# A change to a kernel

A Trainium2 kernel in raw Bass. Each change is traced through the code before it is run; then its result is given, and at the end why.

## The inputs

From the reference program:

~~~python
D_MODEL = 1024
BATCH = 1
SEQ = 1024
DEPTH = 1
DEC_BATCH = 1
DEC_SEQ = 512
PAST_LEN = 128
MIX_WIDTH = D_MODEL
POOL_WIDTH = MIX_WIDTH // 2
HG_WIDTH = MIX_WIDTH - POOL_WIDTH
POOL_WINDOWS = (2, 4, 8, 16)
POOL_GROUPS = len(POOL_WINDOWS)
POOL_GROUP_DIM = POOL_WIDTH // POOL_GROUPS
HG_EXPAND = 128
HG_HEADS = HG_WIDTH // HG_EXPAND
HG_DK = HG_EXPAND
HG_DV = HG_WIDTH // HG_HEADS
CHUNK = 16
IN_COLS = POOL_WIDTH + 5 * HG_WIDTH
N_GROUPS = 4
EXPERTS_PER_GROUP = 8
N_EXPERTS = N_GROUPS * EXPERTS_PER_GROUP
TOP_K = 2
D_EXPERT = D_MODEL // 2
EXPERT_BLOCK = 128
EPS = 1e-6
kernel_name = 'hybrid_pool_hgrn2_hiermoe_encoder'
_drawn_inputs = setup_inputs
def setup_inputs(seed: int = 0) -> dict:
    key = jax.random.key(seed)
    ks = jax.random.split(key, 20)
    def nrm(k, shape, scale):
        return jax.random.normal(k, shape, jnp.float32) * scale
    return {
        'x_prompt': nrm(ks[0], (BATCH, SEQ, D_MODEL), 1.0),
        'x_sample': nrm(ks[1], (DEC_BATCH, DEC_SEQ, D_MODEL), 1.0),
        'w_in': nrm(ks[2], (DEPTH, D_MODEL, IN_COLS), D_MODEL ** -0.5),
        'w_out': nrm(ks[3], (DEPTH, MIX_WIDTH, D_MODEL), MIX_WIDTH ** -0.5),
        'pool_w': nrm(ks[4], (DEPTH, POOL_GROUPS, POOL_GROUP_DIM, POOL_GROUP_DIM), POOL_GROUP_DIM ** -0.5),
        'pool_scale': 1.0 + nrm(ks[5], (DEPTH, POOL_WIDTH), 0.02),
        'hg_lb_fwd': nrm(ks[6], (DEPTH + 1, HG_WIDTH), 0.5),
        'hg_lb_bwd': nrm(ks[7], (DEPTH + 1, HG_WIDTH), 0.5),
        'hg_norm_gain': 1.0 + nrm(ks[8], (DEPTH, HG_DV), 0.02),
        'norm_mix': 1.0 + nrm(ks[9], (DEPTH, D_MODEL), 0.02),
        'norm_ffn': 1.0 + nrm(ks[10], (DEPTH, D_MODEL), 0.02),
        'router_group_w': nrm(ks[11], (DEPTH, D_MODEL, N_GROUPS), D_MODEL ** -0.5),
        'router_group_b': nrm(ks[12], (DEPTH, N_GROUPS), 0.01),
        'router_expert_w': nrm(ks[13], (DEPTH, D_MODEL, N_EXPERTS), D_MODEL ** -0.5),
        'router_expert_b': nrm(ks[14], (DEPTH, N_EXPERTS), 0.01),
        'expert_w1': nrm(ks[15], (DEPTH, N_EXPERTS, D_MODEL, D_EXPERT), D_MODEL ** -0.5),
        'expert_w3': nrm(ks[16], (DEPTH, N_EXPERTS, D_MODEL, D_EXPERT), D_MODEL ** -0.5),
        'expert_w2': nrm(ks[17], (DEPTH, N_EXPERTS, D_EXPERT, D_MODEL), D_EXPERT ** -0.5),
        'norm_final': 1.0 + nrm(ks[18], (D_MODEL,), 0.02),
    }
def setup_inputs(seed=0):
    import zlib
    import numpy as np
    out = dict(_drawn_inputs(seed))
    spreads = {}
    factors = {'pool_scale': 8.324,
     'hg_norm_gain': 11.744,
     'router_group_b': 15.991,
     'router_expert_b': 16.537,
     'norm_final': 8.404,
     'norm_ffn': 3.816}
    for name, (base, spread) in spreads.items():
        noise = np.random.default_rng([zlib.crc32(name.encode()), seed]).standard_normal(out[name].shape)
        drawn = base * np.exp(spread * noise) if base else spread * noise
        out[name] = jnp.asarray(drawn.astype(out[name].dtype))
    for name, factor in factors.items():
        out[name] = (out[name] * factor).astype(out[name].dtype)
    return out
~~~

## The kernel

This version passes the check below. Parts that the changes do not touch are left out, as marked.

~~~python
import concourse.bass as bass
from concourse import mybir
from contextlib import ExitStack
P = 128
D = 1024
KT = D // P
T_PROMPT, T_SAMPLE = 1024, 512
T = T_PROMPT + T_SAMPLE
NT = T // P
GT = 512
NG = T // GT
BG = GT // P
HEADS = 4
SUB = 32
NSUB = P // SUB
WIDTH = 512
Q, FF, FB, OG, VAL = range(5)
SECTION_COLUMN = [1 * WIDTH, 2 * WIDTH, 3 * WIDTH, 5 * WIDTH, 4 * WIDTH]
SECTIONS = len(SECTION_COLUMN)
UNITS = SECTIONS * NG
POOLS = 4
POOL_UNITS = POOLS * NG
WINDOWS = (2, 4, 8, 16)
PAD = 8
POOL_W = T + 4 * PAD
XCH = 4
XK = KT // XCH
PARTS_OF_POOL = ((0, T_PROMPT), (T_PROMPT + 2 * PAD, T_SAMPLE))
EPS = 1e-6
FWD, BWD = 0, 1
STEPS = [(BWD, 2), (BWD, 1), (BWD, 0), (FWD, 0), (FWD, 1), (FWD, 2)]
NEW_SEQUENCE = {(BWD, 2), (BWD, 1), (FWD, 0), (FWD, 2)}
NS = len(STEPS)
BEFORE, PER_STEP = 3, 2
assert BEFORE + NS * PER_STEP == UNITS
W_LOADS = [(), (0,), (), (1,), (2,), (3, 4)]
PK = POOLS + HEADS - 2
HALF = 512
PARTS = 2 * NT
PARTS_PER_STEP = PARTS // NS
N_GROUPS, PER_GROUP = 4, 8
NE = N_GROUPS * PER_GROUP
NLOG = N_GROUPS + NE
FE = 512
FT = FE // P
MAX_BLOCKS = (2 * T + NE * (P - 1)) // P
MIN_BLOCKS = 2 * T // P
EIGHT = 8
BLOCK_COLUMNS = MAX_BLOCKS + 2
C_MIX, C_SCALE, C_GAIN, C_LB = 0, KT, KT + POOLS, KT + POOLS + 1
C_N = C_LB + 4 * HEADS
R_FFN, R_FINAL, R_BIAS = 0, D, 2 * D
R_N = 2 * D + NLOG
def pool_column(t):
    return PAD + t + (2 * PAD if t >= T_PROMPT else 0)
def static(i, value):
    return isinstance(i, int) and i == value
def trunk_program(nc, x_all, x_t, w_in, w_out, pool_w, cols, rows, edge_weights, router_w,
                  w1, w3, w2, out):
    f32, i32, u32 = mybir.dt.float32, mybir.dt.int32, mybir.dt.uint32
    ALU, ACT, AX = mybir.AluOpType, mybir.ActivationFunctionType, mybir.AxisListType
    ds = bass.ds
    def scratch(name, shape, dt=f32):
        return nc.dram_tensor(name, shape, dt, kind="Internal").ap()
# ... lines 65 to 70 left out
    def sb(stack, name, shape, dt=f32):
        return stack.enter_context(nc.sbuf_tensor(name, shape, dt))
    with always:
        def sem(name):
            return always.enter_context(nc.semaphore(name))
        bank = [always.enter_context(nc.psum_tensor(f"bank{i}", [P, 512], f32)) for i in range(8)]
# ... lines 77 to 86 left out
            def __init__(self, tensor):
                self.tensor, self.at = tensor, 0
            def take(self, *dims):
                n = 1
                for d in dims:
                    n *= d
                names = "abcd"[:len(dims)]
                flat = self.tensor[:, self.at:self.at + n]
                self.at += n
                if len(dims) == 1:
                    return flat
                return flat.rearrange(f"p ({' '.join(names)}) -> p {' '.join(names)}",
                                      **{c: d for c, d in zip(names[1:], dims[1:])})
# ... lines 100 to 119 left out
        w2t = Region(wide).take(2, FT, D)
# ... lines 121 to 137 left out
        LW = NSUB * (P + SUB)
# ... lines 139 to 173 left out
        gate_of = sb(experts, "gate_of", [P, BLOCK_COLUMNS])
        expert_of = sb(experts, "expert_of", [P, BLOCK_COLUMNS], i32)
        blocks_over = sb(experts, "blocks_over", [P, 1], i32)
        group_rank = sb(blockwise, "group_rank", [P, N_GROUPS])
        expert_rank = sb(blockwise, "expert_rank", [P, NE])
        token_id = sb(blockwise, "token_id", [P, NT])
        row_id = sb(blockwise, "row_id", [P, 1])
        lane = sb(blockwise, "lane", [P, P])
        before = sb(blockwise, "before", [P, P])
        masked = sb(blockwise, "masked", [P, NT, NE])
        pick = [sb(blockwise, f"pick{j}", [P, NT, NE]) for j in range(2)]
        work = sb(blockwise, "work", [P, NT, NE])
        slots = sb(blockwise, "slots", [P, NT, NE])
        grp = sb(blockwise, "grp", [P, NT, N_GROUPS])
        top = sb(blockwise, "top", [P, 4, NT])
        offset = sb(blockwise, "offset", [P, NT + 1, NE])
        tokens_up = sb(blockwise, "tokens_up", [P, NE], i32)
        bcount = sb(blockwise, "bcount", [P, NE])
        bend = sb(blockwise, "bend", [P, NE])
        bcmp = sb(blockwise, "bcmp", [P, NE])
        bsum = sb(blockwise, "bsum", [P, 1])
        where = sb(blockwise, "where", [P, 2, NT])
# ... lines 196 to 292 left out
        w3_loaded = [sem(f"w3_loaded{s}") for s in range(2)]
        w2_loaded = [sem(f"w2_loaded{s}") for s in range(2)]
        xgT_ready = sem("xgT_ready")
        xgT_copied = sem("xgT_copied")
# ... lines 297 to 301 left out
        hidT_copied = sem("hidT_copied")
        y_ready = sem("y_ready")
        y_copied = sem("y_copied")
        y_added = [sem(f"y_added{s}") for s in range(2)]
# ... lines 306 to 312 left out
        PROJ = bank[0:3]
        TK, TV, KV, SC, OUT = bank[3:8]
        XSUM = bank[7]
        MS = TV
        FIRST_CONSTS, CONSTS = 4, 10
        def ge(eng, s, value):
            if not isinstance(value, int) or value > 0:
                eng.wait_ge(s, value)
        class Chain:
            def __init__(self, eng, s):
                self.eng, self.sem, self.base, self.n, self.off, self.per = eng, s, 0, 0, None, 0
            def value(self):
                return self.base + self.n if self.off is None else self.off * self.per + (self.base + self.n)
            def link(self, ins):
                ins.then_inc(self.sem, 1)
                self.n += 1
                self.eng.wait_ge(self.sem, self.value())
            def start(self):
                self.base, self.n = self.base + self.n, 0
            def enter(self, off, per):
                self.start()
                self.off, self.per = off, per
            def leave(self, iterations):
                assert self.n == self.per, (self.n, self.per)
                self.base, self.n, self.off = self.base + self.per * iterations, 0, None
        def heads_loop(eng, chain, body):
            chain.start()
            body(0)
            per = chain.n
            with eng.Fori(1, HEADS - 1) as h:
                chain.enter(h - 1, per)
                body(h)
            chain.leave(HEADS - 2)
            body(HEADS - 1)
        def in_slot(h, n):
            per_head = 16 * sum(3 if STEPS[m][0] == BWD else 2 for m in range(n % 2, NS, 2))
            return h * per_head + 16 * sum(3 if STEPS[m][0] == BWD else 2 for m in range(n % 2, n + 1, 2))
        def unit_number(h, u):
            return h * UNITS + (POOL_UNITS + u)
        def by_dve(u):
            return u // NG in (Q, OG)
        def wait_left_bank(eng, h, u):
            count = sum(by_dve(v) == by_dve(u) for v in range(u + 1))
            per_head = sum(by_dve(v) == by_dve(u) for v in range(UNITS))
            eng.wait_ge(dve_units if by_dve(u) else act_units, h * per_head + (count + (POOL_UNITS if by_dve(u) else 0)))
        def blocks_loop(eng, first, used, body):
            pairs = (MIN_BLOCKS - first) // 2
            with eng.Fori(0, pairs) as i:
                for j in range(2):
                    body(2 * i + (first + j), (first + j) % 2)
            rest = first + 2 * pairs
            with eng.Fori(0, -(-(MAX_BLOCKS - rest) // EIGHT)) as k:
                with eng.If(k * EIGHT + rest < used):
                    with eng.Fori(0, EIGHT // 2) as i:
                        for j in range(2):
                            with eng.If(k * EIGHT + 2 * i + (rest + j) < used):
                                body(k * EIGHT + 2 * i + (rest + j), (first + j) % 2)
        block = always.enter_context(nc.Block())
        @block.sync
        def _(sp):
            def load_x(g):
                for c in range(XCH):
                    sp.dma_start(nT[:, c * XK:(c + 1) * XK, g * GT:(g + 1) * GT],
                                 x_t[c * XK * P:(c + 1) * XK * P, g * GT:(g + 1) * GT].rearrange("(k p) t -> p k t", p=P)
                                 ).then_inc(x_loaded[g][c], 16)
            def load_w(column, s):
                sp.dma_start(wsec[:, s, :, :].rearrange("p k n -> p (k n)"),
                             w_in[ds(column, P), :]).then_inc(w_loaded[s], 16)
            load_x(0)
            for c in range(1, POOLS):
# ... lines 383 to 395 left out
            def load_part(t):
                ge(sp, part_ready, 2 * t - 2)
                sp.dma_start(mixp[:, t % 2, :, :],
                             mix_dram[0:PK * P, t * P:(t + 1) * P].rearrange("(k p) n -> p k n", p=P)
                             ).then_inc(mixp_loaded[t % 2], 16)
                sp.dma_start(xp[:, t % 2, :], x_all[t * P:(t + 1) * P, :]).then_inc(xp_loaded[t % 2], 16)
            def load_wout(target, k0, k1, signal):
                sp.dma_start(target[:, :, :],
                             w_out[k0 * P:k1 * P, :].rearrange("(k p) n -> p k n", p=P)).then_inc(signal, 16)
            def recurrence_loads(h):
                if static(h, HEADS - 1):
                    sp.wait_ge(gemm_done, unit_number(HEADS - 1, UNITS))
                    for j in range(NG):
# ... lines 409 to 413 left out
                for n, (d, g) in enumerate(STEPS):
                    if static(h, HEADS - 1) and n >= 2:
                        load_part(2 * n - 2)
                        load_part(2 * n - 1)
                    ge(sp, kT_ready, h * NS + (n - 1))
                    for j, sec in enumerate((Q, FF + d, VAL)[:3 if d == BWD else 2]):
                        sp.dma_start(rin[:, n % 2, j, :],
                                     u_dram[ds((h * SECTIONS + sec) * P, P), g * GT:(g + 1) * GT]
                                     ).then_inc(rin_loaded[n % 2], 16)
                    if d == BWD:
                        gg = NG - 1 - g
                        ge(sp, mix_ready, h * NG + (gg + 1 - NG))
                        sp.dma_start(ogate[:, gg, :],
                                     u_dram[ds((h * SECTIONS + OG) * P, P), gg * GT:(gg + 1) * GT]
                                     ).then_inc(ogate_loaded[gg], 16)
                    for sec in (() if isinstance(h, int) and h >= HEADS - 2 else W_LOADS[n]):
# ... lines 430 to 442 left out
            def load_tile(t, s):
                sp.dma_start(mixt[:, s, :, :],
                             mix_dram[PK * P:KT * P, ds(t * P, P)].rearrange("(k p) n -> p k n", p=P)).then_inc(mixt_loaded[s], 16)
                sp.dma_start(xres[:, s, :], part_dram[ds(t * P, P), :]).then_inc(xres_loaded[s], 16)
            def store_tile(t, s):
                sp.wait_ge(xn_ready, t + 1)
                sp.dma_start(x1_dram[ds(t * P, P), :], x1t[:, s, :]).then_inc(x1_stored[s], 16)
                sp.dma_start(xn_dram[ds(t * P, P), :], xnt[:, s, :]).then_inc(xn_stored[s], 16)
            sp.wait_ge(mix_stored[0], 16 * (POOLS + HEADS))
            for s in range(3):
                sp.wait_ge(part_stored[s], 16 * (2 * BG // 3 + 1))
            load_tile(0, 0)
            load_tile(1, 1)
            for t in range(2):
                sp.wait_ge(x1_ready, 2 * t + 2)
                load_tile(t + 2, t)
                store_tile(t, t)
            for s in range(3):
                sp.wait_ge(part_stored[s], 16 * PARTS // 3)
            for g in range(1, NG):
                sp.wait_ge(mix_stored[g], 16 * (POOLS + HEADS))
            with sp.Fori(1, NT // 2 - 1) as i:
                for s in range(2):
                    sp.wait_ge(x1_ready, 4 * i + (2 * s + 2))
                    load_tile(2 * i + (s + 2), s)
                    store_tile(2 * i + s, s)
            for s in range(2):
                store_tile(NT - 2 + s, s)
            sp.wait_ge(tails_zeroed, 32)
            for s in range(2):
                sp.wait_ge(x1_stored[s], 8 * NT)
                sp.wait_ge(xn_stored[s], 8 * NT)
            sp.wait_ge(blocks_known, 1)
            used = sp.value_load(blocks_over[0:1, 0:1], min_val=0, max_val=MAX_BLOCKS - MIN_BLOCKS) + MIN_BLOCKS
            def load_expert(b, s):
                e = sp.value_load(expert_of[0:1, ds(b, 1)], min_val=0, max_val=NE - 1)
                if not isinstance(b, int):
                    sp.wait_ge(h1_ready, b - 1)
                sp.dma_start(w1t[:, s, :, :].rearrange("p k n -> p (k n)"), w1[ds(e * P, P), :]
                             ).then_inc(w1_loaded[s], 16)
                if not isinstance(b, int):
                    sp.wait_ge(h3_ready, b - 1)
                sp.dma_start(w3t[:, s, :, :].rearrange("p k n -> p (k n)"), w3[ds(e * P, P), :]
                             ).then_inc(w3_loaded[s], 16)
                if not isinstance(b, int):
                    sp.wait_ge(y_ready, 2 * b - 2)
                elif b == 0:
                    sp.wait_ge(xg_loaded[0], 16)
                sp.dma_start(w2t[:, s, :, :].rearrange("p k n -> p (k n)"), w2[ds(e * P, P), :]
                             ).then_inc(w2_loaded[s], 16)
            load_expert(0, 0)
            load_expert(1, 1)
            blocks_loop(sp, 2, used, load_expert)
            for s in range(2):
                sp.wait_ge(y_added[s], 16 * ((used + (1 - s)) >> 1))
            for i in range(NT // 2):
                sp.dma_start(final[:, 2 * i:2 * i + 2, :], x1_dram[2 * i * P:(2 * i + 2) * P, :].rearrange(
                    "(t p) d -> p t d", p=P)).then_inc(final_loaded[i], 16)
            with sp.Fori(0, NT) as t:
                sp.wait_ge(out_ready, 2 * t + 2)
                sp.dma_start(out[ds(t * P, P), :], final[:, ds(t, 1), :].rearrange("p o d -> p (o d)")
                             ).then_inc(out_stored, 16)
            sp.wait_ge(out_stored, 16 * NT)
        @block.gpsimd
        def _(pool):
            n = [0]
            def made(ins):
                ins.then_inc(consts_ready, 1)
                n[0] += 1
                pool.wait_ge(consts_ready, n[0])
            made(pool.memset(ident[:, :], 0.0))
            made(pool.affine_select(out=ident[:, :], in_=ident[:, :], compare_op=ALU.not_equal, fill=1.0,
                                    base=0, pattern=[[-1, P]], channel_multiplier=1))
            made(pool.memset(ones[:, :], 1.0))
            made(pool.memset(eps_col[:, :], EPS))
            assert n[0] == FIRST_CONSTS
            pool.wait_ge(cols_loaded, 16)
            for c in range(1, POOLS):
                pool.wait_ge(w_loaded[c], 16)
                pool.tensor_tensor(wsec[:, c, :, :], wsec[:, c, :, :],
                                   colc[:, C_MIX:C_MIX + KT].unsqueeze(2).to_broadcast([P, KT, P]),
                                   ALU.mult).then_inc(wgain_ready[c], 1)
            for c in range(POOLS):
                for lo, length in PARTS_OF_POOL:
                    pool.memset(ptok[c][:, lo:lo + PAD], 0.0).then_inc(pads_zeroed, 1)
                    pool.memset(ptok[c][:, lo + PAD + length:lo + 2 * PAD + length], 0.0).then_inc(pads_zeroed, 1)
            made(pool.memset(scan_mask[:, :], 1.0))
            made(pool.memset(scan_mask[:, :].rearrange("p (b c) -> p b c", c=P)[:, :, 0:1], 0.0))
            for d in (FWD, BWD):
                sign = 1 if d == FWD else -1
                made(pool.affine_select(out=tri[d][:, :], in_=ones[:, :], compare_op=ALU.is_ge, fill=0.0,
                                        base=0, pattern=[[sign, P]], channel_multiplier=-sign))
# ... lines 535 to 538 left out
            def store_unit(h, u):
                s, (sec, g) = u % 3, divmod(u, NG)
                wait_left_bank(pool, h, u)
                pool.dma_start(u_dram[ds((h * SECTIONS + sec) * P, P), g * GT:(g + 1) * GT],
                               ustage[:, s, :]).then_inc(u_stored[s], 16)
            def store_mix(row, g):
                pool.dma_start(mix_dram[ds(row, P), g * GT:(g + 1) * GT],
                               mixst[:, g, :]).then_inc(mix_stored[g], 16)
            for c in range(POOLS):
# ... lines 548 to 554 left out
            def store_part(v):
                t, half = divmod(v, 2)
                pool.wait_ge(part_ready, v + 1)
                pool.dma_start(part_dram[t * P:(t + 1) * P, half * HALF:(half + 1) * HALF],
                               ustage[:, v % 3, :]).then_inc(part_stored[v % 3], 16)
            def recurrence_stores(h):
                more = not static(h, HEADS - 1)
                for u in range(BEFORE if more else 0):
                    store_unit(h + 1, u)
                if not more:
                    store_part(0)
                    store_part(1)
                for n, (d, g) in enumerate(STEPS):
# ... lines 568 to 576 left out
                    if more:
                        store_unit(h + 1, BEFORE + PER_STEP * n + 1)
                    elif n + 1 < NS:
                        store_part(PARTS_PER_STEP * n + 4)
                        store_part(PARTS_PER_STEP * n + 5)
# ... lines 582 to 590 left out
            pool.iota(group_rank[:, :], pattern=[[-1, N_GROUPS]], base=N_GROUPS, channel_multiplier=0,
                      allow_small_or_imprecise_dtypes=True)
            pool.iota(expert_rank[:, :], pattern=[[-1, NE]], base=NE, channel_multiplier=0,
                      allow_small_or_imprecise_dtypes=True)
            pool.iota(token_id[:, :], pattern=[[P, NT]], base=-T, channel_multiplier=1,
# ... lines 596 to 607 left out
            for s in range(2):
                pool.wait_ge(xn_stored[s], 8 * NT)
                pool.wait_ge(x1_stored[s], 8 * NT)
            used = pool.value_load(blocks_over[0:1, 0:1], min_val=0, max_val=MAX_BLOCKS - MIN_BLOCKS) + MIN_BLOCKS
            def gather_rows(b, s):
                pool.wait_ge(gidx_ready, b + 1)
                pool.sem_inc(pool_turn, 1)
                pool.indirect_dma_start(out=xg[:, s, :], out_offset=None, in_=xn_dram[:, :],
                                        in_offset=bass.IndirectOffsetOnAxis(ap=gidx[:, s:s + 1], axis=0)
                                        ).then_inc(xg_loaded[s], 16)
            def add_outputs(b, s):
                pool.wait_ge(y_copied, 2 * b + 2)
                if not static(b, 0):
                    pool.wait_ge(y_added[1 - s], 8 * b + (8 * s))
                pool.sem_inc(pool_turn, 1)
                pool.indirect_dma_start(out=x1_dram[:, :],
                                        out_offset=bass.IndirectOffsetOnAxis(ap=sidx[:, s:s + 1], axis=0),
                                        in_=yst[:, s, :], in_offset=None, compute_op=ALU.add
                                        ).then_inc(y_added[s], 16)
# ... lines 627 to 632 left out
            def rows_in_and_out(b, s):
                gather_rows(b + 2, s)
                add_outputs(b - 1, 1 - s)
            blocks_loop(pool, 3, used, rows_in_and_out)
            for s in range(2):
                with pool.If(((used + (1 - s)) & 1) < 1):
                    add_outputs(used - 1, s)
            for s in range(2):
                pool.wait_ge(xg_loaded[s], 16 * ((used + (3 - s)) >> 1))
        @block.scalar
        def _(act):
# ... lines 644 to 648 left out
            def squares_of(g):
                ge(act, sum_ready, g)
                for c in range(XCH):
                    act.wait_ge(x_loaded[g][c], 16)
                    act.activation(squares[:, c * XK:(c + 1) * XK, :],
                                   nT[:, c * XK:(c + 1) * XK, g * GT:(g + 1) * GT], ACT.Square).then_inc(sq_ready, 1)
            def inverse_token_rms(g):
                cs = slice(g * GT, (g + 1) * GT)
                act.wait_ge(meansq_ready, g + 1)
                chain.link(act.activation(rstd_row[:, cs], XSUM[:, :], ACT.Ln, scale=1.0 / D, bias=eps_col[:, 0:1]))
                act.activation(rstd_row[:, cs], rstd_row[:, cs], ACT.Exp, scale=-0.5).then_inc(rstd_ready, 1)
# ... lines 660 to 671 left out
            def pool_outputs(c):
                for g in range(NG):
                    act.wait_ge(py_ready, c * NG + g + 1)
                    ge(act, mix_stored[g], 16 * c)
                    act.activation(mixst[:, g, :], bank[3 + g][:, :], ACT.Copy,
                                   scale=colc[:, C_SCALE + c:C_SCALE + c + 1]).then_inc(pmix_ready, 1)
            def gate_unit(h, u):
                act.wait_ge(gemm_done, unit_number(h, u + 1))
                if by_dve(u):
                    ge(act, dve_units, h * (2 * NG) + (sum(by_dve(v) for v in range(u)) + POOL_UNITS))
                    act.activation(usig[:, :], PROJ[u % 3][:, :], ACT.Sigmoid).then_inc(usig_ready, 1)
                else:
                    ge(act, u_stored[u % 3], h * (16 * SECTIONS) + 16 * (u // 3))
                    act.activation(ustage[:, u % 3, :], PROJ[u % 3][:, :],
                                   ACT.Copy if u // NG == VAL else ACT.Sigmoid).then_inc(act_units, 1)
            def log_forget(h, n):
                d = STEPS[n][0]
                act.wait_ge(rin_loaded[n % 2], in_slot(h, n))
                if n == 0:
                    act.wait_ge(lb_ready, h + 1)
                ge(act, dist_ready, h * NS + n)
                act.activation(logf[:, :], rin[:, n % 2, 1, :], ACT.Ln, scale=lbcur[:, 3 * d + 1:3 * d + 2],
                               bias=lbcur[:, 3 * d:3 * d + 1]).then_inc(logf_ready, 1)
            def exponentials(h, n):
                d = STEPS[n][0]
                sign = 1.0 if d == FWD else -1.0
                act.wait_ge(dist_ready, h * NS + (n + 1))
                act.activation(edges_exp[:, n % 2, :, :], edges[:, :, :], ACT.Exp)
                act.activation(exk[:, :], dist[:, :], ACT.Exp, scale=-sign)
                act.activation(exq[:, :], dist[:, :], ACT.Exp, scale=sign).then_inc(exps_ready, 1)
            def to_tokens(h, n):
                d, g = STEPS[n]
                act.wait_ge(kT_ready, h * NS + (n + 1))
                if d == BWD:
                    act.activation(vtok[:, g * BG:(g + 1) * BG, :],
                                   TV[:, :].rearrange("p (b c) -> p b c", c=P), ACT.Copy)
                act.activation(ktok[:, :, :], TK[:, :].rearrange("p (b c) -> p b c", c=P),
                               ACT.Copy).then_inc(ktok_ready, 1)
            def inverse_rms(h, k):
                act.wait_ge(ms_ready, h * NG + (k + 1))
                ge(act, mix_ready, h * NG + k)
                chain.link(act.activation(rms[:, :], MS[:, :], ACT.Ln, scale=1.0 / P, bias=eps_col[:, 0:1]))
                act.activation(rms[:, :], rms[:, :], ACT.Exp, scale=-0.5).then_inc(rr_ready, 1)
            def outputs(h, n):
                d, g = STEPS[n]
                if d == BWD:
                    act.wait_ge(o_ready, h * NS + (n + 1))
                    act.activation(obwd[:, g * GT:(g + 1) * GT], OUT[:, :], ACT.Copy).then_inc(ob_ready, 1)
                else:
                    act.wait_ge(osum_ready, h * NG + (g + 1))
                    act.activation(osq[:, :], osum[:, :], ACT.Square).then_inc(osq_ready, 1)
            def recurrence(h):
                more = not static(h, HEADS - 1)
                log_forget(h, 0)
                if more:
# ... lines 727 to 755 left out
            chain.start()
            def square_sum(done, count, x, junk, signal):
                act.wait_ge(done, count)
                chain.link(act.activation(junk, x, ACT.Square, accum_out=ss[:, 0:1]))
                act.activation(ss[:, 1:2], ss[:, 0:1], ACT.Sqrt, bias=eps_col[:, 0:1],
                               scale=1.0 / D).then_inc(signal, 1)
            def copy_xnT(t):
                for half in range(2):
                    act.wait_ge(xnT_ready, 2 * t + (half + 1))
                    act.activation(xnT[:, half * KT // 2:(half + 1) * KT // 2, :],
                                   bank[4 + half][:, :].rearrange("p (k c) -> p k c", c=P),
                                   ACT.Copy).then_inc(xnT_copied, 1)
            def project(t, s):
                if not isinstance(t, int):
                    act.wait_ge(xn_stored[s], 8 * t - 8 * s)
                    act.wait_ge(xnT_ready, 2 * t - 2)
                square_sum(x1_ready, 2 * t + 2, x1t[:, s, :], xnt[:, s, :], rms2_ready)
            project(0, 0)
            project(1, 1)
            chain.start()
            with act.Fori(1, NT // 2) as i:
                chain.enter(i - 1, 2)
                for s in range(2):
                    copy_xnT(2 * i + (s - 2))
                    project(2 * i + s, s)
            chain.leave(NT // 2 - 1)
            copy_xnT(NT - 2)
            copy_xnT(NT - 1)
            act.wait_ge(gexp_ready, 1)
            act.activation(grp[:, :, :], grp[:, :, :], ACT.Exp).then_inc(gexp_done, 1)
            act.wait_ge(gexp_ready, 2)
            act.activation(top[:, 1, :], top[:, 1, :], ACT.Exp).then_inc(gexp_done, 1)
            act.wait_ge(routed, 1)
            used = act.value_load(blocks_over[0:1, 0:1], min_val=0, max_val=MAX_BLOCKS - MIN_BLOCKS) + MIN_BLOCKS
            def copy_xgT(b):
                for half in range(2):
                    act.wait_ge(xgT_ready, 2 * b + (half + 1))
                    act.activation(xgT[:, half * KT // 2:(half + 1) * KT // 2, :],
                                   bank[half][:, :].rearrange("p (k c) -> p k c", c=P),
                                   ACT.Copy).then_inc(xgT_copied, 1)
            def expert_block(b, s):
                act.wait_ge(h1_ready, b + 1)
                ge(act, hid_ready, b)
                act.activation(sil[:, :], bank[2][:, :], ACT.Silu).then_inc(sil_ready, 1)
                copy_xgT(b + 1)
            copy_xgT(0)
            expert_block(0, 0)
            blocks_loop(act, 1, used, expert_block)
            chain.start()
            act.wait_ge(y_copied, 2 * used)
            for t in range(NT):
                if t % 2 == 0:
                    act.wait_ge(final_loaded[t // 2], 16)
                chain.link(act.activation(junk[:, :], final[:, t, :], ACT.Square, accum_out=fss[:, 0, t:t + 1]))
                act.activation(fss[:, 1, t:t + 1], fss[:, 0, t:t + 1], ACT.Sqrt, bias=eps_col[:, 0:1],
                               scale=1.0 / D).then_inc(rms3_ready, 1)
        @block.vector
        def _(dve):
            chain = Chain(dve, dve_step)
            link = chain.link
            dve.wait_ge(cols_loaded, 16)
            def sum_squares(g):
                for c in range(XCH):
                    dve.wait_ge(sq_ready, g * XCH + c + 1)
                    if c:
                        link(dve.tensor_tensor(squares[:, 0:XK, :], squares[:, 0:XK, :],
                                               squares[:, c * XK:(c + 1) * XK, :], ALU.add))
                ge(dve, meansq_ready, g)
                dve.tensor_tensor(square_sum[:, :], squares[:, 0, :], squares[:, 1, :], ALU.add).then_inc(sum_ready, 1)
            def normalise(g):
                cs = slice(g * GT, (g + 1) * GT)
                dve.wait_ge(gemm_done, (g + 1) * POOLS)
                for k in range(KT):
                    dve.scalar_tensor_tensor(out=nT[:, k, cs], in0=nT[:, k, cs], scalar=colc[:, C_MIX + k:C_MIX + k + 1],
                                             in1=rstd_row[:, cs], op0=ALU.mult, op1=ALU.mult).then_inc(nT_ready, 1)
            dve.wait_ge(w_loaded[0], 16)
            dve.tensor_tensor(wsec[:, 0, :, :], wsec[:, 0, :, :],
                              colc[:, C_MIX:C_MIX + KT].unsqueeze(2).to_broadcast([P, KT, P]),
                              ALU.mult).then_inc(wgain_ready[0], 1)
            rows2 = colc[:, C_LB:C_N].rearrange("p (d r h) -> p d r h", d=2, r=2)
            link(dve.tensor_tensor(lbx[:, :, :], rows2[:, :, 0, :], rows2[:, :, 1, :], ALU.max))
            dve.tensor_tensor(lbw[:, :, :, :], rows2, lbx[:, :, :].unsqueeze(2).to_broadcast([P, 2, 2, HEADS]),
                              ALU.subtract).then_inc(lbw_ready, 1)
            def into_tokens(g, c):
                j = g * POOLS + c
                if c == 0:
                    dve.wait_ge(rstd_ready, g + 1)
                dve.wait_ge(gemm_done, j + 1)
                c0 = pool_column(g * GT)
                dve.tensor_tensor(ptok[c][:, c0:c0 + GT], PROJ[j % 3][:, :], rstd_row[:, g * GT:(g + 1) * GT],
                                  ALU.mult).then_inc(dve_units, 1)
            def pool_windows(c, part, units):
                dve.wait_ge(dve_units, units)
                first, length = PARTS_OF_POOL[part]
                a, b, lo, hi = ptok[c], pwin[0], first, first + length + 2 * PAD
# ... lines 851 to 893 left out
            def silu_unit(h, u):
                if not by_dve(u):
                    return
                ge(dve, u_stored[u % 3], h * (16 * SECTIONS) + 16 * (u // 3))
                dve.wait_ge(usig_ready, h * (2 * NG) + sum(by_dve(v) for v in range(u + 1)))
                dve.tensor_tensor(ustage[:, u % 3, :], usig[:, :], PROJ[u % 3][:, :],
                                  ALU.mult).then_inc(dve_units, 1)
            def subs(x):
                return x[:, :].rearrange("p (s c) -> p s c", c=SUB)
            def blocks(x):
                return x[:, :].rearrange("p (b s c) -> p b s c", s=NSUB, c=SUB)
            def exponents(h, n):
                d = STEPS[n][0]
                if n == 0:
                    dve.tensor_copy(lbcur[:, :], lbs[:, ds(h, 1), :].rearrange("p o c -> p (o c)")).then_inc(lb_ready, 1)
                    dve.wait_ge(lb_ready, h + 1)
                dve.wait_ge(rin_loaded[n % 2], in_slot(h, n))
# ... lines 911 to 952 left out
            def state_queries(h, n):
                ge(dve, o_ready, h * NS + n)
                dve.tensor_tensor(blocks(qint), blocks(qs),
                                  edges_exp[:, n % 2, :, 3:7].unsqueeze(3).to_broadcast([P, BG, NSUB, SUB]),
                                  ALU.mult).then_inc(qint_ready, 1)
# ... lines 958 to 980 left out
            def sum_outputs(h, n):
                g = STEPS[n][1]
                dve.wait_ge(o_ready, h * NS + (n + 1))
                dve.wait_ge(ob_ready, h * NG + NG)
                dve.tensor_tensor(osum[:, :], OUT[:, :], obwd[:, g * GT:(g + 1) * GT], ALU.add).then_inc(osum_ready, 1)
            def mixer_output(h, g):
                dve.wait_ge(rr_ready, h * NG + (g + 1))
                dve.wait_ge(mix_stored[g], h * 16 + 16 * POOLS)
                link(dve.scalar_tensor_tensor(out=mixst[:, g, :], in0=osum[:, :], scalar=colc[:, C_GAIN:C_GAIN + 1],
                                              in1=rms[:, :], op0=ALU.mult, op1=ALU.mult))
                dve.wait_ge(ogate_loaded[g], h * 16 + 16)
                dve.tensor_tensor(mixst[:, g, :], mixst[:, g, :], ogate[:, g, :], ALU.mult).then_inc(mix_ready, 1)
            def add_part(v):
                t, half = divmod(v, 2)
                if half == 0:
                    dve.wait_ge(xp_loaded[t % 2], 16 * (t // 2) + 16)
                if v < 3:
                    dve.wait_ge(u_stored[v % 3], HEADS * 16 * SECTIONS)
                else:
                    dve.wait_ge(part_stored[v % 3], 16 * (v // 3))
                dve.wait_ge(part_done, v + 1)
                dve.tensor_tensor(ustage[:, v % 3, :], PROJ[v % 3][:, :],
                                  xp[:, t % 2, half * HALF:(half + 1) * HALF], ALU.add).then_inc(part_ready, 1)
            def recurrence(h):
                more = not static(h, HEADS - 1)
                exponents(h, 0)
                if more:
# ... lines 1008 to 1015 left out
                for n, (d, g) in enumerate(STEPS):
# ... lines 1017 to 1029 left out
                    if d == FWD and g > 0:
                        mixer_output(h, g - 1)
                    if not more and n + 1 < NS:
                        add_part(PARTS_PER_STEP * n + 4)
                        add_part(PARTS_PER_STEP * n + 5)
# ... lines 1035 to 1045 left out
            def residual(t, s):
                dve.wait_ge(xres_loaded[s], t * 8 + (16 - 8 * s))
                if not isinstance(t, int):
                    dve.wait_ge(x1_stored[s], 8 * t - 8 * s)
                for half in range(2):
# ... lines 1051 to 1059 left out
            def add_bias(t):
                dve.wait_ge(router_ready, t + 1)
                dve.tensor_tensor(logits[:, ds(t, 1), :].rearrange("p o c -> p (o c)"), bank[6][:, 0:NLOG],
                                  rowc[:, R_BIAS:R_BIAS + NLOG], ALU.add).then_inc(logits_ready, 1)
            dve.wait_ge(wrest_loaded, 48)
# ... lines 1065 to 1078 left out
            BIG = 1.0e30
            over_tiles = [P, NT, NE]
            def spread(x, n):
                return x.unsqueeze(2).to_broadcast([P, NT, n])
            def first_max(values, rank, n, best, scratch_, chosen):
                ranks = rank.unsqueeze(1).to_broadcast([P, NT, n])
                link(dve.tensor_reduce(best, values, axis=AX.X, op=ALU.max))
                link(dve.tensor_tensor(scratch_, values, spread(best, n), ALU.is_equal))
                link(dve.tensor_tensor(scratch_, scratch_, ranks, ALU.mult))
                link(dve.tensor_reduce(top[:, 3, :], scratch_, axis=AX.X, op=ALU.max))
                link(dve.tensor_tensor(chosen, ranks, spread(top[:, 3, :], n), ALU.is_equal))
# ... lines 1090 to 1098 left out
            link(dve.tensor_tensor(masked[:, :, :], work[:, :, :], e_logits, ALU.add))
            first_max(masked[:, :, :], expert_rank[:, :], NE, top[:, 0, :], work[:, :, :], pick[0][:, :, :])
            link(dve.scalar_tensor_tensor(out=masked[:, :, :], in0=pick[0][:, :, :], scalar=-BIG,
                                          in1=masked[:, :, :], op0=ALU.mult, op1=ALU.add))
            first_max(masked[:, :, :], expert_rank[:, :], NE, top[:, 1, :], work[:, :, :], pick[1][:, :, :])
            dve.tensor_tensor(top[:, 1, :], top[:, 1, :], top[:, 0, :], ALU.subtract).then_inc(gexp_ready, 1)
            dve.tensor_tensor(work[:, :, :], pick[0][:, :, :], pick[1][:, :, :], ALU.add).then_inc(picks_ready, 1)
# ... lines 1106 to 1112 left out
            dve.wait_ge(count_ready, 1)
            totals = bank[1][:, 0:NT * NE].rearrange("p (t e) -> p t e", e=NE)
            link(dve.memset(offset[:, 0, :], 0.0))
            for t in range(NT):
# ... lines 1117 to 1119 left out
            link(dve.tensor_copy(bcount[:, :], tokens_up[:, :]))
            link(dve.memset(bcmp[:, 0:NE], 1.0))
            link(dve.tensor_tensor_scan(bend[:, :], bcmp[:, 0:NE], bcount[:, :], 0.0, ALU.mult, ALU.add))
            link(dve.tensor_scalar(blocks_over[:, :], bend[:, NE - 1:NE], -float(MIN_BLOCKS), None, ALU.add))
            nb = BLOCK_COLUMNS
            link(dve.tensor_scalar(bcmp[:, 0:NE], bend[:, :], row_id[:, 0:1], None, ALU.is_le))
            link(dve.tensor_reduce(bsum[:, 0:1], bcmp[:, 0:NE], axis=AX.X, op=ALU.add))
            dve.tensor_scalar(bsum[:, 0:1], bsum[:, 0:1], float(NE - 1), None, ALU.min).then_inc(bexp_ready, 1)
            link(dve.tensor_tensor(bend[:, :], bend[:, :], bcount[:, :], ALU.subtract))
            link(dve.tensor_scalar(bend[:, :], bend[:, :], float(P), None, ALU.mult))
            link(dve.tensor_tensor(slots[:, :, :], bank[0][:, 0:NT * NE].rearrange("p (t e) -> p t e", e=NE),
                                   offset[:, 0:NT, :], ALU.add))
            link(dve.tensor_tensor(slots[:, :, :], slots[:, :, :],
                                   bend[:, :].unsqueeze(1).to_broadcast(over_tiles), ALU.add))
            dve.wait_ge(bexp_turned, 1)
            dve.tensor_copy(expert_of[0:1, :], bank[3][0:1, 0:nb]).then_inc(blocks_known, 1)
            for j in range(2):
                link(dve.tensor_tensor(masked[:, :, :], pick[j][:, :, :], slots[:, :, :], ALU.mult))
# ... lines 1138 to 1157 left out
            def next_rows(b, s):
                if not (isinstance(b, int) and b < 2):
                    dve.wait_ge(xg_loaded[s], b * 8 - 8 * s)
                    dve.wait_ge(xgT_ready, 2 * b - 2)
                dve.tensor_copy(gidx[:, s:s + 1], token_of[:, ds(b, 1)]).then_inc(gidx_ready, 1)
            def hidden(b):
                dve.wait_ge(sil_ready, b + 1)
                dve.wait_ge(h3_ready, b + 1)
                ge(dve, hidT_ready, b)
                dve.tensor_tensor(hid[:, :], sil[:, :], bank[3][:, :], ALU.mult).then_inc(hid_ready, 1)
            def copy_hidT(b):
                dve.wait_ge(hidT_ready, b + 1)
                dve.tensor_copy(hidT[:, :, :], bank[4][:, :].rearrange("p (k c) -> p k c", c=P)
                                ).then_inc(hidT_copied, 1)
            def copy_y(b, s):
                if not (isinstance(b, int) and b < 2):
                    dve.wait_ge(y_added[s], b * 8 - 8 * s)
                dve.tensor_copy(sidx[:, s:s + 1], token_of[:, ds(b, 1)])
                for half in range(2):
                    dve.wait_ge(y_ready, 2 * b + (half + 1))
                    dve.tensor_scalar(yst[:, s, half * 512:(half + 1) * 512], bank[5 + half][:, :],
                                      gate_of[:, ds(b, 1)], None, ALU.mult).then_inc(y_copied, 1)
            next_rows(0, 0)
            next_rows(1, 1)
# ... lines 1182 to 1190 left out
            def expert_step(b, s):
                next_rows(b + 2, s)
                copy_hidT(b - 1)
                hidden(b)
                copy_y(b - 1, 1 - s)
            expert_step(1, 1)
            expert_step(2, 0)
            blocks_loop(dve, 3, used, expert_step)
            dve.wait_ge(hidT_ready, used)
            dve.tensor_copy(hidT[:, :, :], bank[4][:, :].rearrange("p (k c) -> p k c", c=P)).then_inc(hidT_copied, 1)
            for s in range(2):
                with dve.If(((used + (1 - s)) & 1) < 1):
                    copy_y(used - 1, s)
            dve.wait_ge(xgT_copied, 2 * used + 2)
            for half in range(2):
                dve.tensor_copy(bank[half][:, :], rowc[:, R_FINAL + half * 512:R_FINAL + (half + 1) * 512]
# ... lines 1207 to 1219 left out
        def _(pe):
            pe.wait_ge(consts_ready, FIRST_CONSTS)
            def product(u, slot, g):
                for k in range(KT):
                    last = pe.matmul(PROJ[u % 3][:, :], wsec[:, slot, k, :], nT[:, k, g * GT:(g + 1) * GT],
                                     start=(k == 0), stop=(k == KT - 1))
                last.then_inc(gemm_done, 1)
            def pool_unit(g, c):
                j = g * POOLS + c
                if g == 0:
                    pe.wait_ge(wgain_ready[c], 1)
                ge(pe, dve_units, j - 2)
                for k in range(KT):
                    if c == 0 and k % XK == 0:
                        pe.wait_ge(x_loaded[g][k // XK], 16)
                    last = pe.matmul(PROJ[j % 3][:, :], wsec[:, c, k, :], nT[:, k, g * GT:(g + 1) * GT],
                                     start=(k == 0), stop=(k == KT - 1))
                last.then_inc(gemm_done, 1)
            def mean_squares(g):
                pe.wait_ge(sum_ready, g + 1)
                ge(pe, rstd_ready, g)
                pe.matmul(XSUM[:, :], ones[:, :], square_sum[:, :], start=True, stop=True).then_inc(meansq_ready, 1)
# ... lines 1242 to 1254 left out
            def pool_map(c):
                pe.wait_ge(pooled_ready, POOLS + c + 1)
                if c == 0:
                    pe.wait_ge(wpool_loaded, 16)
                for g in range(NG):
                    ge(pe, pmix_ready, (c - 1) * NG + g + 1)
                    c0 = pool_column(g * GT)
                    pe.matmul(bank[3 + g][:, :], wpool[:, c, :], ptok[c][:, c0:c0 + GT],
                              start=True, stop=True).then_inc(py_ready, 1)
# ... lines 1264 to 1323 left out
            def mean_square(h, g):
                pe.wait_ge(osq_ready, h * NG + (g + 1))
                if g == 0:
                    pe.wait_ge(ktok_ready, h * NS + NG)
                ge(pe, rr_ready, h * NG + g)
                pe.matmul(MS[:, :], ones[:, :], osq[:, :], start=True, stop=True).then_inc(ms_ready, 1)
# ... lines 1330 to 1371 left out
            def project_half(t, s, half):
                if half == 0:
                    pe.wait_ge(mixt_loaded[s], t * 8 + (16 - 8 * s))
                if not (isinstance(t, int) and t < 2):
                    pe.wait_ge(x1_ready, 2 * t - 3 + half)
                for k in range(PK, KT):
                    last = pe.matmul(bank[2 * s + half][:, :], mixt[:, s, k - PK, :],
                                     wrest[:, k - PK, half * HALF:(half + 1) * HALF], start=(k == PK), stop=(k == KT - 1))
                last.then_inc(wo_ready, 1)
            def transpose_tile(t, s):
                if static(t, 0):
                    pe.wait_ge(rr_ready, HEADS * NG)
                pe.wait_ge(xn_ready, t + 1)
                for half in range(2):
                    ge(pe, xnT_copied, 2 * t + (half - 1))
                    for k in range(KT // 2):
                        c0 = (half * KT // 2 + k) * P
                        last = pe.transpose(bank[4 + half][:, k * P:(k + 1) * P], xnt[:, s, c0:c0 + P], ident[:, :])
                    last.then_inc(xnT_ready, 1)
            def by_column_tile(target, n, stationary, moving, first, final):
                for c0 in range(0, P, SUB):
                    last = pe.matmul(target[c0:c0 + SUB, 0:n], stationary[:, c0:c0 + SUB], moving,
                                     start=first, stop=final, tile_position=(0, c0))
                return last
            def route_tile(t):
                pe.wait_ge(xnT_copied, 2 * t + 2)
                ge(pe, logits_ready, t)
                for k in range(KT):
                    last = by_column_tile(bank[6], NLOG, xnT[:, k, :], rw[:, k, :], k == 0, k == KT - 1)
                last.then_inc(router_ready, 1)
# ... lines 1402 to 1420 left out
            pe.matmul(bank[0][:, 0:NT * NE], before[:, :], chosen, start=True, stop=True)
            pe.matmul(bank[1][:, 0:NT * NE], ones[:, :], chosen, start=True, stop=True).then_inc(count_ready, 1)
            nb = BLOCK_COLUMNS
            pe.wait_ge(bexp_ready, 1)
# ... lines 1425 to 1431 left out
            def sum_gates(c0, c1):
                for c in range(c0, c1):
                    pe.wait_ge(hotg_ready, c + 1)
                    last = by_column_tile(bank[7], nb, hot[:, c, :], hotg[:, c, :], c == 0, c == 2 * NT - 1)
                if c1 == 2 * NT:
                    last.then_inc(gates_summed, 1)
# ... lines 1438 to 1440 left out
            def transpose_rows(b, s):
                pe.wait_ge(xg_loaded[s], b * 8 + (16 - 8 * s))
                for half in range(2):
                    ge(pe, xgT_copied, 2 * b + (half - 1))
                    for k in range(KT // 2):
                        c0 = (half * KT // 2 + k) * P
                        last = pe.transpose(bank[half][:, k * P:(k + 1) * P], xg[:, s, c0:c0 + P], ident[:, :])
                    last.then_inc(xgT_ready, 1)
            def up(b, s, weights, loaded, out_bank, free, done):
                pe.wait_ge(loaded[s], b * 8 + (16 - 8 * s))
                ge(pe, free, b)
                for k in range(KT):
                    last = pe.matmul(bank[out_bank][:, :], xgT[:, k, :], weights[:, s, k, :],
                                     start=(k == 0), stop=(k == KT - 1))
                last.then_inc(done, 1)
            def first_up(b, s):
                pe.wait_ge(xgT_copied, 2 * b + 2)
                up(b, s, w1t, w1_loaded, 2, sil_ready, h1_ready)
            def second_up(b, s):
                up(b, s, w3t, w3_loaded, 3, hid_ready, h3_ready)
            def transpose_hidden(b):
                pe.wait_ge(hid_ready, b + 1)
                ge(pe, hidT_copied, b)
                for k in range(FT):
                    last = pe.transpose(bank[4][:, k * P:(k + 1) * P], hid[:, k * P:(k + 1) * P], ident[:, :])
                last.then_inc(hidT_ready, 1)
            def down(b, s):
                pe.wait_ge(w2_loaded[s], b * 8 + (16 - 8 * s))
                pe.wait_ge(hidT_copied, b + 1)
                for half in range(2):
                    ge(pe, y_copied, 2 * b + (half - 1))
                    for k in range(FT):
                        last = pe.matmul(bank[5 + half][:, :], hidT[:, k, :], w2t[:, s, k, half * 512:(half + 1) * 512],
                                         start=(k == 0), stop=(k == FT - 1))
                    last.then_inc(y_ready, 1)
            transpose_rows(0, 0)
            first_up(0, 0)
# ... lines 1478 to 1480 left out
            def expert_step(b, s):
                first_up(b, s)
                transpose_hidden(b - 1)
                second_up(b, s)
                transpose_rows(b + 1, 1 - s)
                down(b - 1, 1 - s)
# ... lines 1487 to 1493 left out
def kernel(**inputs):
# ... lines 1495 to 1511 left out
    def by_partition(w, parts):
        lead, n = w.shape[0], w.shape[-1]
        return np.ascontiguousarray(w.reshape(lead, parts, P, n).transpose(0, 2, 1, 3)).reshape(lead * P, parts * n)
# ... lines 1515 to 1523 left out
    args = [nc.dram_tensor(k, v.shape, f32, kind="ExternalInput").ap() for k, v in arrays.items()]
    out = nc.dram_tensor("y", (T, D), f32, kind="ExternalOutput").ap()
# ... lines 1526 to 1529 left out
~~~

## The check

Each version is built for the chip and then run in the instruction-level simulator with its race detector on. The run must end, and the outputs must be finite and agree with the reference within bounds. A version can fail by a data race, a semaphore race, a deadlock, NaN or inf, wrong values, a read of memory that it has not written, or a refusal by the build. The simulator fills memory that was never written with NaN and refuses most reads of bytes that still belong to an earlier tile. The race detector takes semaphore waits and drains, with what follows from them, as order. Queue order serves between TensorE's matmuls and transposes, except in the row-tile case below; on another engine it does not order a compute instruction's write after an earlier compute instruction's read, whatever the distance. It also counts as data races, when nothing orders them, two engines on one PSUM bank and 32-partition quadrant, reads included; two matmuls from different row tiles of one tiling mode into one bank and quadrant; and two Pool instructions in which different Q7 cores both read or both write the same 16 partitions, the cores being counted from each operand's start partition. A wait on an engine's compute instruction covers its earlier compute instructions. Most reads of SBUF or PSUM bytes last written under another tensor's name are refused, padding included.

## Change 1, to the kernel above

~~~diff
--- before.py
+++ after.py
@@ -485,8 +485,8 @@
                 sp.dma_start(w3t[:, s, :, :].rearrange("p k n -> p (k n)"), w3[ds(e * P, P), :]
                              ).then_inc(w3_loaded[s], 16)
                 if not isinstance(b, int):
-                    sp.wait_ge(y_ready, 2 * b - 2)
-                elif b == 0:
+                    return
+                if b == 0:
                     sp.wait_ge(xg_loaded[0], 16)
                 sp.dma_start(w2t[:, s, :, :].rearrange("p k n -> p (k n)"), w2[ds(e * P, P), :]
                              ).then_inc(w2_loaded[s], 16)
@@ -798,6 +798,11 @@
                 ge(act, hid_ready, b)
                 act.activation(sil[:, :], bank[2][:, :], ACT.Silu).then_inc(sil_ready, 1)
                 copy_xgT(b + 1)
+                if not static(b, 0):
+                    e = act.value_load(expert_of[0:1, ds(b + 1, 1)], min_val=0, max_val=NE - 1)
+                    act.wait_ge(y_ready, 2 * b)
+                    act.dma_start(w2t[:, 1 - s, :, :].rearrange("p k n -> p (k n)"), w2[ds(e * P, P), :]
+                                  ).then_inc(w2_loaded[1 - s], 16)
             copy_xgT(0)
             expert_block(0, 0)
             blocks_loop(act, 1, used, expert_block)
~~~

### Trace

1. The hunks.
 - Hunk 1, `load_expert` on SP: for a dynamic `b` it now returns after the w1 and w3 loads. The `y_ready` wait and the w2 load go. Blocks 0 and 1 still load all three.
 - Hunk 2, `expert_block` on ScalarE: for `b` other than static 0 it reads `expert_of[b + 1]`, waits `y_ready >= 2 * b`, and loads `w2t` slot `1 - s`, raising `w2_loaded[1 - s]` by 16.

2. Which blocks get a w2 load? MIN_BLOCKS is 3072 // 128 = 24 and MAX_BLOCKS is 7136 // 128 = 55. `blocks_loop(act, 1, used, ...)` makes 11 pairs, blocks 1 to 22, then 23 up to `used - 1` under the Ifs. The new loads are for blocks 2 to `used`. The old SP loop, `blocks_loop(sp, 2, used, load_expert)`, stopped at `used - 1`. No needed block is missing, and one extra load, for block `used`, appears.

3. Are slot and index right? At b=1, s=1, block 2 goes to slot 0; at b=2, s=0, block 3 goes to slot 1; at b=22, s=0, block 23 goes to slot 1. The largest column is 55, and BLOCK_COLUMNS is 57. The expert id is capped by `float(NE - 1)`, so even the surplus read gives a legal w2 row.

4. Is `expert_of` visible to ScalarE? It is written before `blocks_known`. At b=1 ScalarE has waited `h1_ready >= 2`; TensorE had waited `w1_loaded[1]`, whose DMA SP issued after `sp.wait_ge(blocks_known, 1)`. That chain orders the write before the new read.

5. Is the slot free when overwritten? Its previous user is `down(b - 1, 1 - s)`. Two increments per block make `y_ready` 2 after block 0 and 2b after block b-1. At b=1 the wait is 2, at b=22 it is 44. `down` itself waited for the earlier load, so write after write is ordered too.

6. Do the counts of `w2_loaded` hold? Block 2 wants 2*8 + 16 = 32 on slot 0: 16 from SP and 16 from ScalarE. Block 3 wants 24 + 8 = 32 on slot 1. The next increment of a slot follows the previous consumer's wait through `y_ready`, so two loads never fill one count together.

7. Can the new ScalarE wait close a cycle? In TensorE step b the order is `first_up(b)`, `transpose_hidden(b - 1)`, `second_up(b)`, `transpose_rows(b + 1)`, `down(b - 1)`. ScalarE has already issued Silu of b and both copies of b+1. `down(b - 1)` needs `hidT_copied` b, the w2 load issued in ScalarE step b-2, and `copy_y(b - 2)` from VectorE's step b-1. None needs ScalarE beyond its wait. The last `down(used - 1)` uses the load from step `used - 2`. No cycle follows.

8. Is the DMA legal? The Trainium skill's DMA page makes a copy issued from ACT an HWDGE copy, and this one is plain fp32 from DRAM to SBUF, with no cast.

9. What follows the lost SP wait? w1 and w3 keep `h1_ready` and `h3_ready`. Before loading `final`, SP waits `y_added`, which reaches back through `y_copied` and `y_ready` to every consumed w2 load.

10. Is the surplus load covered likewise? With used=40, ScalarE at b=39 waits `y_ready >= 78` and loads block 40 into slot 0. `w2_loaded[0]` goes from 320 to 336. The last slot-0 waiter, `down(38)`, asks 38*8 + 16 = 320. No printed line waits for 336. ScalarE next waits `y_copied >= 80`, which says nothing of this DMA. By contrast the surplus gathers are collected by `pool.wait_ge(xg_loaded[s], ...)`.

11. Can anything touch those bytes afterwards? `w2t = Region(wide).take(2, FT, D)` is a view of a shared tensor, and SP later writes `final`, 48 KiB per partition, after `y_added` only. The placement of `final` is left out. If it lies in `wide`, the surplus write into a 16 KiB slot is unordered with `final`'s loads. The DMA page's rule is that only the completion semaphore orders two DMAs, and none is waited on here.

12. Weighing: the steady state is ordered, counted and free of cycles. The one open fault is the load for block `used`, which nothing waits for, into shared memory that the closing phase may reuse. Its proof depends on an allocation that is left out, so the forecast leans narrowly to a data race between it and the loads of `final`.

Verdict before the run: it fails with a data race (chance of passing: 45 in 100).

### Result

The version failed with a semaphore race.

~~~text
SemaphoreRace: The program ends on core 0 but no engine of the core is ordered after these semaphore increments. Wait for each on core 0 before the program ends (a plain Pool drain also waits for Pool's own DMAs):
  semaphore $221 w2_loaded0: Activation (I-2101) (incremented it to 288)
~~~

## Trying a fix

Step 10 found it: `w2_loaded0` at 288 is 18 loads, so `used` is 34 and I-2101 is the surplus load of block 34. Waiting on SP, before the `final` loads, also covers the reuse in step 11. Slot `s` needs `16 * ((used + (2 - s)) >> 1)`.

~~~diff
--- before.py
+++ after.py
@@ -496,4 +496,5 @@
             for s in range(2):
                 sp.wait_ge(y_added[s], 16 * ((used + (1 - s)) >> 1))
+                sp.wait_ge(w2_loaded[s], 16 * ((used + (2 - s)) >> 1))
             for i in range(NT // 2):
                 sp.dma_start(final[:, 2 * i:2 * i + 2, :], x1_dram[2 * i * P:(2 * i + 2) * P, :].rearrange(
~~~

Blocks 0 to `used` make 35 loads at `used` 34: 18 on slot 0 and 17 on slot 1, so SP waits for 288 and 272, exactly the final counts. ScalarE issues the last load after `y_ready >= 66`, which needs nothing from SP's closing phase, so no deadlock follows. SP is then ordered after every increment before it loads `final`. The remaining risk is a fault in left-out lines, which looks small. Chance of passing: 90 in 100.

The patched version passed the check.

The run confirms that the patched version passes; it was not run on a chip. The patch cures the fault: SP waits for the full count of both slots before the `final` loads. It gives up the overlap of those loads with the surplus load, which still runs and feeds no `down`. The run does not show whether `w2t` and `final` share bytes, since the waits order them either way.

## Why change 1 failed

Under this check, some engine must be ordered after each DMA's semaphore increment when the program ends; the message states the rule for the increments it lists. Before the change, SP's `blocks_loop(sp, 2, used, load_expert)` stopped at `used - 1`, so every w2 load had a `down` that waited for it. Harm on a chip from a DMA still in flight at the end was not tested.

The trace in hindsight. Step 10 found the cause, with the contrast to `pool.wait_ge(xg_loaded[s], ...)`.

Step 11 then turned the finding into a possible overlap of `w2t` with `final`, and step 12 ranked that conditional overlap first. The unwaited increment needed no overlap and is certain for every `used`: the surplus falls in slot 0 when `used` is even and in slot 1 when it is odd. The verdict named a data race, and the run reported a semaphore race.

The check lists the two apart. The kernel's own endings, `sp.wait_ge(out_stored, 16 * NT)` and the closing `xg_loaded` waits, collect increments that no consumer waits for.

The patched version places its waits on SP ahead of the `final` loads, so it is ordered whether or not the overlap of step 11 exists. Its pass therefore does not decide that question.

To carry over. When a prefetch moves into a loop that runs one block ahead, count the increments of its semaphore against the largest value any engine waits for. Under this check some engine must be ordered after a surplus load's increment before the program ends, even when nobody reads the data: by a wait or, for Pool's own DMAs, by a plain Pool drain.
